# A change to a kernel

A Trainium2 kernel in Tile. Each change is traced through the code before it is run; then its result is given, and at the end why.

## The inputs

From the reference program:

~~~python
D_MODEL = 1024
BATCH = 1
SEQ = 1024
DEPTH = 1
DEC_BATCH = 1
DEC_SEQ = 32
PAST_LEN = 2048
CHUNK = 64
QBLK = 128
PE_DIM = 256
DA_HEADS = 4
DA_HD = 64
DA_VD = 2 * DA_HD
RT_HEADS = 4
RT_KD = 128
RT_VD = 128
D_FF = 2816
CONV_W = 3
N_BUCKETS = 32
MAX_DIST = 128
EPS = 1e-6
ROPE_BASE = 10000.0
DA_Q = DA_HEADS * 2 * DA_HD
DA_K = DA_HEADS * 2 * DA_HD
DA_V = DA_HEADS * DA_VD
RT_Q = RT_HEADS * RT_KD
RT_K = RT_HEADS * RT_KD
RT_V = RT_HEADS * RT_VD
RT_G = RT_HEADS * RT_VD
IN_WIDTHS = (DA_Q, DA_K, DA_V, RT_Q, RT_K, RT_V, RT_G, D_MODEL, D_MODEL)
D_IN = DA_Q + DA_K + DA_V + RT_Q + RT_K + RT_V + RT_G + 2 * D_MODEL
kernel_name = "diffattn_retention_parallel_streaming_encoder"
_first_inputs = setup_inputs
_narrow_inputs = setup_inputs
~~~

The reference program's inputs, by name, type and shape:

~~~text
x_prompt: float32 [1, 1024, 1024]
x_sample: float32 [1, 32, 1024]
p_prompt: float32 [1, 1, 1024, 256]
p_sample: float32 [1, 1, 32, 256]
cache_k: float32 [1, 1, 2048, 4, 128]
cache_v: float32 [1, 1, 2048, 4, 128]
state_ret: float32 [1, 1, 4, 128, 128]
state_conv: float32 [1, 1, 2, 2816]
rel_bias: float32 [32, 4]
g_mix: float32 [1, 1024]
w_in: float32 [1, 1024, 5632]
g_q: float32 [1, 64]
g_k: float32 [1, 64]
lam_q1: float32 [1, 64]
lam_k1: float32 [1, 64]
lam_q2: float32 [1, 64]
lam_k2: float32 [1, 64]
g_da: float32 [1, 128]
g_rt: float32 [1, 128]
w_bd: float32 [1, 512, 1024]
w_br: float32 [1, 512, 1024]
w_o: float32 [1, 1024, 1024]
g_ffn: float32 [1, 1024]
w_g: float32 [1, 1024, 2816]
w_u: float32 [1, 1024, 2816]
conv_w: float32 [1, 3, 2816]
conv_b: float32 [1, 2816]
w_d: float32 [1, 2816, 1024]
g_pe: float32 [1, 1024]
w_pe: float32 [1, 256, 1024]
w_pg: float32 [1, 1024, 1024]
~~~

## The kernel

This version passes the check below. Parts that the changes do not touch are left out, as marked.

~~~python
from contextlib import ExitStack
import numpy as np
import concourse.bass as bass
import concourse.tile as tile
from concourse import mybir
from concourse._compat import with_exitstack
F32 = mybir.dt.float32
F32R = mybir.dt.float32r
I32 = mybir.dt.int32
AF = mybir.ActivationFunctionType
ALU = mybir.AluOpType
AX = mybir.AxisListType
SEQ, DEC, D, PAST, FF, PED = 1024, 32, 1024, 2048, 2816, 256
T = SEQ + DEC
H = 4
KD = D // 128
NT = SEQ // 128
NF = FF // 128
NKT = PAST // 128
CW = 352
CHUNKS = [(i * CW, CW) for i in range(T // CW)]
EPS = 1e-6
LAM0 = 0.2
MAGIC = 1597463007.0
C_RM, C_F, C_V, C_MASK, C_J, C_JS = 0, 512, 576, 590, 846, 974
C_ID = C_JS + 64
NC_CONST = C_ID + 128
def _gamma(h):
    return 1.0 - 2.0 ** (-5.0 - h)
def _constants():
    c = np.zeros((128, NC_CONST), np.float64)
    i = np.arange(128)
    j = np.arange(256)
    c[:, C_MASK:C_MASK + 256] = np.where((i[:, None] < 64) & (j[None, :] >= 192), -1e30, 0.0)
    c[127 - i, C_J + i] = 1.0
    c[i, C_ID + i] = 1.0
# ... lines 37 to 40 left out
    for h in range(H):
        g = _gamma(h)
        c[:, C_RM + h * 128:C_RM + (h + 1) * 128] = np.where(
            i[None, :] >= i[:, None], g ** (-(i[:, None] + 1.0)) * scale, 0.0)
        c[:, C_V + h] = g ** (i + 1.0)
        c[:, C_V + 4 + h] = g ** (127.0 - i) * scale
# ... lines 47 to 52 left out
    inv = np.power(10000.0, -np.arange(64) / 64.0).astype(np.float32)
    ang = (inv[:, None] * pos[None, :]).astype(np.float64)
    rot = np.concatenate([np.cos(ang), np.sin(ang)], axis=0)
    rel = np.arange(-255, 128)
# ... lines 57 to 65 left out
def layer_kernel(ctx: ExitStack, tc: tile.TileContext, I, O):
    nc = tc.nc
    V, S, PE, G = nc.vector, nc.scalar, nc.tensor, nc.gpsimd
    def pool(name, bufs=1, stack=ctx, **kw):
        return stack.enter_context(tc.tile_pool(name=name, bufs=bufs, **kw))
# ... lines 71 to 79 left out
    d_xT = dram.tile([KD * 128, T], F32, name="d_xT")
    d_od = dram.tile([H * 128, T], F32, name="d_od")
    d_or = dram.tile([H * 128, T], F32, name="d_or")
    d_gt = dram.tile([2 * KD * 128, T], F32, name="d_gt")
    d_vs = dram.tile([DEC, H * 128], F32, name="d_vs")
    d_b = dram.tile([H, 384], F32, name="d_b")
    def load(out, in_):
        nc.sync.dma_start(out=out, in_=in_)
    def store(out, in_):
        G.dma_start(out=out, in_=in_)
    def gt(n=512):
        return pg.tile([128, 512], F32, name="gt", tag="g")[:, :n]
    def st(n=512):
        return ps_.tile([128, 512], F32, name="st", tag="s")[:, :n]
    def mt(n=512):
        return pm.tile([128, 512], F32, name="mt", tag="m")[:, :n]
    def mtile(n=512, dt=F32):
        return mp.tile([128, n], dt, name="mtile", tag="M", bufs=3)
    def etile():
        return mp.tile([128, CW], F32, name="etile", tag="E", bufs=3)
    def small(n, name="sm", bufs=6):
        return sp.tile([128, n], F32, name=name, tag=f"{name}{n}", bufs=bufs)
    def copy(out, in_):
        S.activation(out, in_, AF.Copy)
    def after(ins, other):
        tc.add_manual_dep(ins.ins, other.ins.name,
                          mybir.DependencyInfo(mybir.DependencyClass.NoSync, mybir.DependencyReason.DATA),
                          reason="order")
        return ins
    def rsqrt_steps(y, ss, n, scale, eps=EPS):
        v = small(n, "rsv", 2)
        t = small(n, "rst", 2)
        V.tensor_scalar(out=v, in0=ss, scalar1=scale, scalar2=eps, op0=ALU.mult, op1=ALU.add)
        yield
        V.tensor_scalar(out=y.bitcast(I32), in0=v.bitcast(I32), scalar1=-0.5, scalar2=MAGIC,
                        op0=ALU.mult, op1=ALU.add)
        yield
        for _ in range(3):
            V.scalar_tensor_tensor(out=t, in0=y, scalar=-0.5, in1=y, op0=ALU.mult, op1=ALU.mult)
            yield
            V.tensor_tensor(out=t, in0=t, in1=v, op=ALU.mult)
            yield
            V.scalar_tensor_tensor(out=y, in0=t, scalar=1.5, in1=y, op0=ALU.add, op1=ALU.mult)
            yield
    def rsqrt(y, ss, n, scale, eps=EPS):
        for _ in rsqrt_steps(y, ss, n, scale, eps):
            pass
    ident = const.tile([128, 128], F32, name="ident")
    S.dma_start(out=ident, in_=I["c_cst"][:, C_ID:C_ID + 128])
    gmix_raw = mtile()[0:8, 0:128]
    S.dma_start(out=gmix_raw, in_=I["g_mix"].rearrange("o (f p) -> (o f) p", p=128))
    ones = const.tile([128, 1], F32, name="ones")
    V.memset(ones, 1.0)
    convw = const.tile([128, 110], F32, name="convw")
    cvec = const.tile([128, 49], F32, name="cvec")
    convb = cvec[:, 0:22]
    gffn, gpe = cvec[:, 30:38], cvec[:, 38:46]
    gmix = const.tile([128, 8], F32, name="gmix")
    gda = const.tile([128, 3], F32, name="gda")
    g_da, g_rt, g_q = gda[:, 0:1], gda[:, 1:2], gda[:, 2:3]
    gm_ps = mt(8)
    PE.transpose(gm_ps, gmix_raw, ident[0:8, 0:8])
    V.tensor_copy(gmix, gm_ps)
    def vectors():
        vraw = mtile()
        S.dma_start(out=vraw[0:66, 0:128], in_=I["conv_w"].rearrange("o w (f p) -> (o w f) p", p=128))
        S.dma_start(out=vraw[66:110, 0:128], in_=I["state_conv"].rearrange("o b w (f p) -> (o b w f) p", p=128))
        S.dma_start(out=vraw[0:22, 128:256], in_=I["conv_b"].rearrange("o (f p) -> (o f) p", p=128))
        for n, nm in enumerate(("g_mix", "g_ffn", "g_pe")):
            S.dma_start(out=vraw[22 + 8 * n:30 + 8 * n, 128:256], in_=I[nm].rearrange("o (f p) -> (o f) p", p=128))
        S.dma_start(out=vraw[46:47, 128:256], in_=I["g_da"])
        S.dma_start(out=vraw[47:48, 128:256], in_=I["g_rt"])
        S.dma_start(out=vraw[48:49, 128:192], in_=I["g_q"])
        S.dma_start(out=vraw[48:49, 192:256], in_=I["g_q"])
# ... lines 154 to 157 left out
        V.tensor_copy(cvec, vps[:, 128:177])
        V.tensor_scalar(out=gda[:, 0:1], in0=cvec[:, 46:47], scalar1=1.0 - LAM0, scalar2=None, op0=ALU.mult)
        V.tensor_scalar(out=gda[:, 1:2], in0=cvec[:, 47:48], scalar1=0.5, scalar2=None, op0=ALU.mult)
        V.tensor_scalar(out=gda[:, 2:3], in0=cvec[:, 48:49], scalar1=0.125, scalar2=None, op0=ALU.mult)
    def load_w(pieces):
        raw = wp.tile([128, 1024], F32, name="wraw", tag="raw", bufs=2)
        for o, w, src in pieces:
            if len(src.shape) == 3:
                k = src.shape[1]
                load(raw.rearrange("p (k c) -> p k c", k=k)[:, :, o:o + w], src)
            else:
                load(raw[:, o:o + w], src)
        return raw
    def split_w(pieces, resident=False):
        raw = pieces if not isinstance(pieces, list) else load_w(pieces)
        parts = []
        if resident:
            res = [ap_.tile([128, 1024], F32R, name="wres", tag="A", bufs=16) for _ in range(2)]
        for i in range(2):
            if resident:
                hi, lo = (x[:, i * 512:(i + 1) * 512] for x in res)
            else:
                hi = wp.tile([128, 512], F32R, name="whi", tag="hi", bufs=6)
                lo = wp.tile([128, 512], F32R, name="wlo", tag="lo", bufs=6)
            r = raw[:, i * 512:(i + 1) * 512]
            S.activation(hi, r, AF.Copy)
            V.tensor_tensor(out=lo, in0=r, in1=hi.bitcast(F32), op=ALU.subtract)
            parts.append((hi, lo))
        return lambda c0, n: tuple(x[:, c0 % 512:c0 % 512 + n] for x in parts[c0 // 512])
    def w_unit(w, cols, kt=KD, late_split=False):
        halves = []
        for h0 in range(0, kt, 4):
            pcs, o = [], 0
            for c0, wd in cols:
                pcs.append((o, wd, w[h0 * 128:(h0 + 4) * 128, c0:c0 + wd].rearrange("(k p) c -> p k c", p=128)))
                o += wd
            halves.append(load_w(pcs) if late_split else split_w(pcs))
        if late_split:
            return halves
        return w_get(halves)
    def w_get(halves):
        return lambda k: halves[k // 4]((k % 4) * 256, 256)
    def w_col(w, c0):
        p = split_w([(0, 128, w[:, c0:c0 + 128].rearrange("(k p) c -> p k c", p=128))])
        return lambda k: p(k * 128, 128)
    def mm3(ps, ws, xs, first=True, last=True):
        n = len(ws)
        for i in range(n):
            (wh, wl), (xh, xl) = ws[i], xs[i]
            PE.matmul(ps, wh, xh, start=first and i == 0, stop=False)
            PE.matmul(ps, wh, xl, start=False, stop=False)
            PE.matmul(ps, wl, xh, start=False, stop=last and i == n - 1)
    def split_x(hi, lo, src, scale=None):
        if scale is None:
            S.activation(hi, src, AF.Copy)
            V.tensor_tensor(out=lo, in0=src, in1=hi.bitcast(F32), op=ALU.subtract)
        else:
            S.activation(hi, src, AF.Copy, scale=scale)
            V.scalar_tensor_tensor(out=lo, in0=src, scalar=scale, in1=hi.bitcast(F32),
                                   op0=ALU.mult, op1=ALU.subtract)
    def fm(get, j, xs, c0, n, out_pool=None):
        ps = gt(n)
        ks = range(len(xs))
        mm3(ps, [tuple(a[:, j * 128:(j + 1) * 128] for a in get(k)) for k in ks],
            [tuple(a[:, c0:c0 + n] for a in xs[k]) for k in ks])
        return ps
    def act_pair(pl, tag, bufs):
        return tuple(pl.tile([128, T], F32R, name="apair", tag=tag, bufs=bufs) for _ in range(2))
    def bcast_rows(dst, r):
        for b0 in range(0, T, 512):
            n = min(512, T - b0)
            ps = mt()
            for o in range(0, n, 128):
                k = min(128, n - o)
                t = (b0 + o) // 128
                PE.matmul(ps[:, o:o + k], r[0:k, t:t + 1].to_broadcast([k, 128]), ident[0:k, 0:k],
                          start=True, stop=True)
            V.tensor_copy(dst[:, b0:b0 + n], ps[:, :n])
    rstd_b = const.tile([128, T], F32, name="rstd_b")
    w_in = I["w_in"][0]
    A = [act_pair(ap_, "A", 16) for _ in range(KD)]
    def gate_unit(u):
        get = w_unit(w_in, [(3584 + u * 256, 256)])
        for j in range(2):
            for c0, n in CHUNKS:
                ps = fm(get, j, A, c0, n)
                z = etile()
                V.tensor_tensor(out=z[:, :n], in0=ps, in1=rstd_b[:, c0:c0 + n], op=ALU.mult)
                S.activation(z[:, :n], z[:, :n], AF.Tanh, scale=0.5)
                r0 = (u * 2 + j) * 128
                store(d_gt[r0:r0 + 128, c0:c0 + n], z[:, :n])
    with ExitStack() as p1s:
        p1 = pool("p1", stack=p1s)
        def ftile(dt=F32):
            return p1.tile([128, T], dt, name="ft", tag="F", bufs=6)
        def ztile():
            return p1.tile([128, 8, 128], F32, name="zt", tag="Z", bufs=3)
        def vtile():
            return p1.tile([128, 8, 128], F32, name="vt", tag="V", bufs=3)
        def ptile(dt=F32):
            return p1.tile([128, 1024], dt, name="pt", tag="P", bufs=3)
        def otile():
            return p1.tile([128, 8, 128], F32, name="ot", tag="O", bufs=1)
        asam = p1.tile([128, KD, 64], F32R, name="asam")
        ssx = const.tile([128, 9], F32, name="ssx")
        V.memset(ssx, 1.0)
        rstd = const.tile([128, 9], F32, name="rstd")
        def tok(t):
            return 128 if t < 8 else 32
        def qk_weights(h, late_split=False):
            return w_unit(w_in, [(h * 128, 128), (512 + h * 128, 128)], late_split=late_split)
        xts = []
        for t in range(9):
            xt = vtile().rearrange("p a b -> p (a b)") if 3 <= t < 6 else ptile()
            load(xt[0:tok(t), :], I["x_prompt"][0, t * 128:(t + 1) * 128, :] if t < 8 else I["x_sample"][0])
            xts.append(xt)
            if t == 1:
                qk0_raw = qk_weights(0, True)
        steps = []
        nst = 0
        def step():
            if steps:
                next(steps.pop(0)[0], None)
        with tc.manual_schedule(engines={mybir.EngineType.DVE}):
            for gi, grp in enumerate([[0], [1], [2, 3], [4, 5], [6, 7], [8]]):
                if gi == 1:
                    qk0 = w_get([split_w(r) for r in qk0_raw])
                for t in grp:
                    n = tok(t)
                    junk = otile().rearrange("p a b -> p (a b)")
                    S.activation(junk[0:n, :], xts[t][0:n, :], AF.Square, accum_out=ssx[0:n, t:t + 1])
                w = sum(tok(t) for t in grp)
                c0 = grp[0] * 128
                for k0 in range(0, KD, 4):
                    nst += 1
                    stg = vtile().rearrange("p a b -> p (a b)") if 6 < nst <= 9 else ftile()
                    xs = stg[:, 0:4 * w].rearrange("p (k c) -> p k c", k=4)
                    for k1 in range(0, 4, 2):
                        ps = st(2 * w)
                        for kk in range(2):
                            k = k0 + k1 + kk
                            for i, t in enumerate(grp):
                                n = tok(t)
                                PE.transpose(ps[:, kk * w + i * 128:kk * w + i * 128 + n],
                                             xts[t][0:n, k * 128:(k + 1) * 128], ident[0:n, 0:n])
                        copy(stg[:, k1 * w:(k1 + 2) * w], ps)
                        for kk in range(2):
                            k = k0 + k1 + kk
                            x1 = stg[:, (k1 + kk) * w:(k1 + kk + 1) * w]
                            hi, lo = A[k][0][:, c0:c0 + w], A[k][1][:, c0:c0 + w]
                            if kk and gi >= 3:
                                S.activation(hi, x1, AF.Copy, scale=gmix[:, k:k + 1])
                            else:
                                V.tensor_scalar(out=hi, in0=x1, scalar1=gmix[:, k:k + 1], scalar2=None, op0=ALU.mult)
                            step()
                            V.scalar_tensor_tensor(out=lo, in0=x1, scalar=gmix[:, k:k + 1], in1=hi.bitcast(F32),
                                                   op0=ALU.mult, op1=ALU.subtract)
                            step()
                    store(d_xT[k0 * 128:(k0 + 4) * 128, c0:c0 + w].rearrange("(k p) c -> p k c", p=128), xs)
                if gi in (1, 2, 3, 5):
                    a, b = {1: (0, 2), 2: (2, 4), 3: (4, 6), 5: (6, 9)}[gi]
                    steps += list(zip([rsqrt_steps(rstd[:, a:b], ssx[:, a:b], b - a, 1.0 / D)] * 12, range(12)))
            while steps:
                step()
        for k in range(KD):
            for i in range(2):
                G.tensor_copy(asam[:, k, 32 * i:32 * i + 32], A[k][i][:, SEQ:T].bitcast(F32))
        cst = p1.tile([128, C_MASK], F32, name="cst")
        cosr = p1.tile([128, T], F32, name="cosr")
        sinr = p1.tile([128, T], F32, name="sinr")
        def rotary_tables():
            load(cst, I["c_cst"][:, 0:C_MASK])
            for i in range(2):
                load(cosr[64 * i:64 * i + 64, :], I["c_rot"][0:64, :])
                load(sinr[64 * i:64 * i + 64, :], I["c_rot"][64:128, :])
            bcast_rows(rstd_b, rstd)
            V.tensor_tensor(out=cosr, in0=cosr, in1=rstd_b, op=ALU.mult)
            V.tensor_tensor(out=sinr[0:64, :], in0=sinr[0:64, :], in1=rstd_b[0:64, :], op=ALU.mult)
            V.scalar_tensor_tensor(out=sinr[64:128, :], in0=sinr[64:128, :], scalar=-1.0, in1=rstd_b[64:128, :],
                                   op0=ALU.mult, op1=ALU.mult)
            V.scalar_tensor_tensor(out=sgn, in0=cst[:, C_V + 13:C_V + 14], scalar=nlam,
                                   in1=cst[:, C_V + 12:C_V + 13], op0=ALU.mult, op1=ALU.add)
        gk = p1.tile([128, 64], F32, name="gk")
        S.dma_start(out=gk, in_=I["g_k"].to_broadcast([128, 64]))
        lam2 = p1.tile([128, 2], F32, name="lam2")
        nlam = p1.tile([128, 1], F32, name="nlam")
        sgn = p1.tile([128, 1], F32, name="sgn")
        rb = p1.tile([32, 4], F32, name="rb")
        bias = p1.tile([128, H, 256], F32, name="bias")
        bias_s = p1.tile([128, 2, 160], F32, name="bias_s")
        def small_tables():
            lamv = mtile()[:, 0:256].rearrange("p (a b) -> p a b", a=4)
            for i, nm in enumerate(("lam_q1", "lam_k1", "lam_q2", "lam_k2")):
                load(lamv[:, i, :], I[nm].to_broadcast([128, 64]))
            lamp = mtile()[:, 0:128].rearrange("p (a b) -> p a b", a=2)
            V.tensor_tensor(out=lamp, in0=lamv[:, 0:4:2, :], in1=lamv[:, 1:4:2, :], op=ALU.mult)
            V.tensor_reduce(out=lam2, in_=lamp, axis=AX.X, op=ALU.add)
            S.activation(lam2, lam2, AF.Exp)
            V.tensor_tensor(out=nlam, in0=lam2[:, 1:2], in1=lam2[:, 0:1], op=ALU.subtract)
            V.tensor_scalar(out=nlam, in0=nlam, scalar1=-LAM0, scalar2=None, op0=ALU.add)
            load(rb, I["rel_bias"])
            hot = mtile()
            load(hot[0:32, 0:384], I["c_hot"])
            bps = mt()
            PE.matmul(bps[0:4, 0:384], rb, hot[0:32, 0:384], start=True, stop=True)
            bsb = mtile()
            V.tensor_copy(bsb[0:4, 0:384], bps[0:4, 0:384])
            load(d_b, bsb[0:4, 0:384])
            bc = mtile()
            load(bc[:, 0:C_ID - C_MASK], I["c_cst"][:, C_MASK:C_ID])
            for h in range(H):
                hank = mtile()
                load(hank[:, 0:256], bass.AP(tensor=d_b.tensor, offset=d_b.offset + 384 * h, ap=[[1, 128], [1, 256]]))
                bp = mt()
                PE.matmul(bp[:, 0:256], bc[:, C_J - C_MASK:C_J - C_MASK + 128], hank[:, 0:256], start=True, stop=True)
                V.tensor_tensor(out=bias[:, h, :], in0=bp[:, 0:256], in1=bc[:, 0:256], op=ALU.add)
                PE.matmul(bp[0:64, 256:416], bc[:, C_JS - C_MASK:C_JS - C_MASK + 64], hank[:, 0:160], start=True, stop=True)
                o = 64 * (h % 2)
                V.tensor_copy(bias_s[o:o + 64, h // 2, :], bp[0:64, 256:416])
        qs = p1.tile([128, H, 128], F32R, name="qs")
# ... lines 378 to 380 left out
        ks_h = p1.tile([128, H, 32], F32R, name="ks_h")
        ks_l = p1.tile([128, H, 32], F32R, name="ks_l")
        vrs = p1.tile([32, H, 128], F32, name="vrs")
        def tok_unit(get, evac):
            for t in range(9):
                n = 128 if t < 8 else 32
                ps = gt(256)
                if t < 8:
                    mm3(ps, [tuple(a[:, t * 128:t * 128 + n] for a in A[k]) for k in range(KD)],
                        [get(k) for k in range(KD)])
                    evac(t, ps)
                    continue
                for k in range(KD):
                    for i, w in enumerate(get(k)):
                        PE.matmul(ps[0:64, :], asam[:, k, :], w, start=k == 0 and i == 0, stop=k == KD - 1 and i == 1)
                z = mtile()
                copy(z[0:32, 0:256], ps[32:64, :])
                V.tensor_tensor(out=z[0:32, 0:256], in0=ps[0:32, :], in1=z[0:32, 0:256], op=ALU.add)
                evac(t, z[0:32, 0:256])
# ... lines 400 to 402 left out
        def qk_unit(h):
            z = [ztile(), ztile()]
            zs = p1.tile([32, 2, 128], F32, name="zs", tag="zs", bufs=1)
            def evac(t, ps):
                if t < 8:
                    for i in range(2):
                        S.activation(z[i][:, t, :], ps[:, i * 128:i * 128 + 128], AF.Copy, scale=rstd[:, t:t + 1])
                else:
                    S.activation(zs, ps.rearrange("p (a b) -> p a b", a=2), AF.Copy, scale=rstd[0:32, 8:9])
            tok_unit(qk0 if h == 0 else qk_weights(h), evac)
            ss = small(36, "ssq", 2)
            V.memset(ss, 1.0)
            r = small(36, "rq", 2)
            for i in range(2):
                sq = ztile()
                V.tensor_tensor(out=sq, in0=z[i], in1=z[i], op=ALU.mult)
                V.tensor_reduce(out=ss[:, i * 16:i * 16 + 16], in_=sq.rearrange("p t (m d) -> p (t m) d", m=2),
                                axis=AX.X, op=ALU.add)
            sq = mtile()
            V.tensor_tensor(out=sq[0:32, 0:256], in0=zs.rearrange("p a b -> p (a b)"),
                            in1=zs.rearrange("p a b -> p (a b)"), op=ALU.mult)
            V.tensor_reduce(out=ss[0:32, 32:36], in_=sq[0:32, 0:256].rearrange("p (a d) -> p a d", d=64),
                            axis=AX.X, op=ALU.add)
            rsqrt(r, ss, 36, 1.0 / 64)
            for i in range(2):
                zz = z[i].rearrange("p t (m d) -> p (t m) d", m=2)
                V.tensor_tensor(out=zz, in0=zz, in1=r[:, i * 16:i * 16 + 16].unsqueeze(2).to_broadcast([128, 16, 64]),
                                op=ALU.mult)
            zz = z[1].rearrange("p t (m d) -> p (t m) d", m=2)
            V.tensor_tensor(out=zz, in0=zz, in1=gk.unsqueeze(1).to_broadcast([128, 16, 64]), op=ALU.mult)
            zz = zs.rearrange("p a (m d) -> p (a m) d", m=2)
            V.tensor_tensor(out=zz, in0=zz, in1=r[0:32, 32:36].unsqueeze(2).to_broadcast([32, 4, 64]), op=ALU.mult)
            zz = zs[:, 1, :].rearrange("p (m d) -> p m d", m=2)
            V.tensor_tensor(out=zz, in0=zz, in1=gk[0:32, :].unsqueeze(1).to_broadcast([32, 2, 64]), op=ALU.mult)
            store(O["k_prompt"][0, 0, :, h, :].rearrange("(t p) d -> p t d", p=128), z[1])
            store(O["k_sample"][0, 0, :, h, :], zs[:, 1, :])
            zqk[h] = (z, zs)
        def qk_prep(h):
            z, zs = zqk.pop(h)
            a1, a2, kh1, kh2, kl1, kl2 = (ftile(F32R) for _ in range(6))
            for b in range(2):
                cs = slice(b * 512, b * 512 + 512)
                ps = st()
                for i in range(4):
                    ins = PE.transpose(ps[:, i * 128:i * 128 + 128], z[0][:, b * 4 + i, :], ident)
                    if last_s:
                        after(ins, last_s[-1])
                for a, o, x in ((a1, 0, 64), (a2, 64, 0)):
                    S.activation(a[o:o + 64, cs], ps[o:o + 64, :], AF.Copy, scale=g_q[o:o + 64])
                    V.scalar_tensor_tensor(out=a[x:x + 64, cs], in0=ps[o:o + 64, :], scalar=g_q[o:o + 64],
                                           in1=a[o:o + 64, cs].bitcast(F32), op0=ALU.mult, op1=ALU.subtract)
                ps = st()
                for i in range(4):
                    ins = PE.transpose(ps[:, i * 128:i * 128 + 128], z[1][:, b * 4 + i, :], ident)
                    if last_s:
                        after(ins, last_s[-1])
                for kh, kl, o, x in ((kh1, kl1, 0, 64), (kh2, kl2, 64, 0)):
                    copy(kh[o:o + 64, cs], ps[o:o + 64, :])
                    copy(kh[x:x + 64, cs], ps[o:o + 64, :])
                    for y in (o, x):
                        V.tensor_tensor(out=kl[y:y + 64, cs], in0=ps[o:o + 64, :],
                                        in1=kh[o:o + 64, cs].bitcast(F32), op=ALU.subtract)
            ps = mt()
            PE.transpose(ps[:, 0:32], zs[:, 0, :], ident[0:32, 0:32])
            PE.transpose(ps[:, 32:64], zs[:, 1, :], ident[0:32, 0:32])
            for o in (0, 64):
                q, ql = slice(o // 2, o // 2 + 32), slice(64 + o // 2, 96 + o // 2)
                S.activation(qs[o:o + 64, h, q], ps[o:o + 64, 0:32], AF.Copy, scale=g_q[o:o + 64])
                V.scalar_tensor_tensor(out=qs[o:o + 64, h, ql], in0=ps[o:o + 64, 0:32], scalar=g_q[o:o + 64],
                                       in1=qs[o:o + 64, h, q].bitcast(F32), op0=ALU.mult, op1=ALU.subtract)
            split_x(ks_h[:, h, :], ks_l[:, h, :], ps[:, 32:64])
            akt[h] = ((a1, kh1, kl1), (a2, kh2, kl2))
        vts = {}
        def v_unit(c0, hp, outs):
            v2 = [vtile(), vtile()]
            def evac(t, ps):
                if t < 8:
                    for i in range(2):
                        S.activation(v2[i][:, t, :], ps[:, i * 128:i * 128 + 128], AF.Copy, scale=rstd[:, t:t + 1])
                else:
                    dst = vrs[:, 2 * hp:2 * hp + 2, :].rearrange("p a b -> p (a b)") if not outs else ps
                    V.tensor_scalar(out=dst, in0=ps, scalar1=rstd[0:32, 8:9], scalar2=None, op0=ALU.mult)
                    if outs:
                        store(O["v_sample"][0, 0, :, 2 * hp:2 * hp + 2, :].rearrange("p h d -> p (h d)"), ps)
                        store(d_vs[:, hp * 256:hp * 256 + 256], ps)
            tok_unit(w_unit(w_in, [(c0 + hp * 256, 256)]), evac)
            for i in range(2):
                vts[2 * hp + i] = v2[i]
                if outs:
                    store(O["v_prompt"][0, 0, :, 2 * hp + i, :].rearrange("(t p) d -> p t d", p=128), v2[i])
        def out_ss(n):
            ss = small(n, "ssn", 2)
            V.memset(ss, 1.0)
            return ss
        def out_evac(dst, src, ss, scale=1.0):
            S.activation(dst, src, AF.Square, scale=scale, accum_out=ss)
            S.activation(dst, src, AF.Copy, scale=scale)
        def head_norm(o3, ss, n):
            np_ = o3.shape[0]
            r = small(n, "rn", 2)
            rsqrt(r, ss, n, 1.0 / 128)
            V.tensor_tensor(out=o3, in0=o3, in1=r[0:np_, :].unsqueeze(2).to_broadcast([np_, n, 128]), op=ALU.mult)
# ... lines 505 to 569 left out
        def att_sample(hp):
# ... lines 571 to 648 left out
            ot = mtile()
            S.activation(ot[:, 0:64], ps[:, 0:64], AF.Copy, scale=g_da)
            store(d_od[256 * hp:256 * hp + 256, SEQ:T].rearrange("(h p) q -> p h q", p=128),
                  ot[:, 0:64].rearrange("p (h q) -> p h q", h=2))
        qkr = {}
        sgr = {}
        def qkr_unit(h):
            get = w_unit(w_in, [(1536 + h * 128, 128), (2048 + h * 128, 128)])
            out = [ftile(), ftile()]
            for j in range(2):
                for c0, n in CHUNKS:
                    ps = fm(get, j, A, c0, n)
                    cs = slice(c0, c0 + n)
                    t1, t2 = etile(), etile()
                    V.tensor_tensor(out=t1[:, :n], in0=ps, in1=cosr[:, cs], op=ALU.mult)
                    V.tensor_tensor(out=t2[0:64, :n], in0=ps[64:128, :], in1=sinr[64:128, cs], op=ALU.mult)
                    V.tensor_tensor(out=t2[64:128, :n], in0=ps[0:64, :], in1=sinr[0:64, cs], op=ALU.mult)
                    G.tensor_tensor(out=out[j][:, cs], in0=t1[:, :n], in1=t2[:, :n], op=ALU.add)
            qkr[h] = out
        def gr_unit(hp):
            get = w_unit(w_in, [(3072 + hp * 256, 256)])
            for j in range(2):
                g = ftile()
                for c0, n in CHUNKS:
                    ps = fm(get, j, A, c0, n)
                    z, t = etile(), etile()
                    V.tensor_tensor(out=z[:, :n], in0=ps, in1=rstd_b[:, c0:c0 + n], op=ALU.mult)
                    S.activation(t[:, :n], z[:, :n], AF.Tanh, scale=0.5)
                    V.scalar_tensor_tensor(out=g[:, c0:c0 + n], in0=t[:, :n], scalar=1.0, in1=z[:, :n],
                                           op0=ALU.add, op1=ALU.mult)
                sgr[2 * hp + j] = g
        def ret(h):
# ... lines 681 to 689 left out
            os_ = p1.tile([32, 1, 128], F32, name="os_", tag="os_", bufs=1)
            rm = cst[:, C_RM + h * 128:C_RM + h * 128 + 128]
            for b in range(2):
                ps = st()
                for i in range(4):
                    c = (b * 4 + i) * 128
                    PE.transpose(ps[:, i * 128:i * 128 + 128], k[:, c:c + 128], ident)
                S.activation(kt[:, b * 4:b * 4 + 4, :].rearrange("p a b -> p (a b)"), ps, AF.Copy,
                             scale=cst[:, C_V + 4 + h:C_V + 5 + h])
            for b in range(2):
# ... lines 700 to 702 left out
                for i in range(4):
# ... lines 704 to 706 left out
                    else:
                        V.scalar_tensor_tensor(out=sall[:, c, :], in0=sall[:, c - 1, :], scalar=float(gam ** 128),
                                               in1=ps[:, i * 128:i * 128 + 128], op0=ALU.mult, op1=ALU.add)
            store(O["ret_prompt"][0, 0, h], sall[:, 7, :])
            for b in range(2):
                ps = st()
# ... lines 713 to 719 left out
                for i in range(4):
# ... lines 721 to 723 left out
                    if c:
                        PE.matmul(po[:, i * 128:i * 128 + 128], q[:, c * 128:c * 128 + 128], sall[:, c - 1, :],
                                  start=False, stop=True)
                for i in range(4):
                    out_evac(o[:, b * 4 + i, :], po[:, i * 128:i * 128 + 128], oss[:, b * 4 + i:b * 4 + i + 1], gq)
# ... lines 729 to 732 left out
            ks = mtile()
            S.activation(ks[0:32, 0:128], ps[0:32, 0:128], AF.Copy, scale=cst[0:32, C_V + 8 + h:C_V + 9 + h])
            PE.matmul(ps[0:32, 128:160], k[:, SEQ:T], q[:, SEQ:T], start=True, stop=True)
            V.tensor_tensor(out=ks[0:32, 128:160], in0=ps[0:32, 128:160], in1=rm[0:32, 0:32], op=ALU.mult)
            PE.matmul(ps[:, 256:384], ks[0:32, 0:128], vrs[:, h, :], start=True, stop=True)
            sn = small(128, "sn", 1)
            V.scalar_tensor_tensor(out=sn, in0=s0, scalar=float(gam ** 32), in1=ps[:, 256:384], op0=ALU.mult, op1=ALU.add)
            store(O["ret_sample"][0, 0, h], sn)
            po = mt(128)
            PE.matmul(po[0:32, :], ks[0:32, 128:160], vrs[:, h, :], start=True, stop=False)
            PE.matmul(po[0:32, :], q[:, SEQ:T], s0, start=False, stop=True)
            out_evac(os_[:, 0, :], po[0:32, :], oss[0:32, 8:9], gq[0:32])
            orr = small(9, "rn", 2)
            rsqrt(orr, oss, 9, 1.0 / 128)
            V.tensor_tensor(out=o, in0=o, in1=orr[:, 0:8].unsqueeze(2).to_broadcast([128, 8, 128]), op=ALU.mult)
            V.tensor_scalar(out=os_[:, 0, :], in0=os_[:, 0, :], scalar1=orr[0:32, 8:9], scalar2=None, op0=ALU.mult)
            for b in range(3):
                ps = mt()
                if b < 2:
                    n = 512
                    for i in range(4):
                        PE.transpose(ps[:, i * 128:i * 128 + 128], o[:, b * 4 + i, :], ident)
                else:
                    n = 32
                    PE.transpose(ps[:, 0:32], os_[:, 0, :], ident[0:32, 0:32])
                ot = mtile()
                V.scalar_tensor_tensor(out=ot[:, :n], in0=ps[:, :n], scalar=g_rt, in1=g[:, b * 512:b * 512 + n],
                                       op0=ALU.mult, op1=ALU.mult)
                store(d_or[h * 128:(h + 1) * 128, b * 512:b * 512 + n], ot[:, :n])
        vectors()
        qk_unit(0)
        qk_prep(0)
        small_tables()
        v_unit(1024, 0, True)
        rotary_tables()
        att(0)
        gate_unit(0)
        qk_unit(1)
        qk_prep(1)
        gate_unit(1)
        qk_unit(2)
        att(1)
        qk_prep(2)
        v_unit(1024, 1, True)
        qk_unit(3)
        att(2)
        gate_unit(2)
        qk_prep(3)
        gate_unit(3)
        att(3)
        v_unit(2560, 0, False)
        gate_unit(4)
        att_sample(0)
        gr_unit(0)
        qkr_unit(0)
        ret(0)
        qkr_unit(1)
        att_sample(1)
        ret(1)
        v_unit(2560, 1, False)
        gr_unit(1)
        qkr_unit(2)
        ret(2)
        qkr_unit(3)
        gate_unit(5)
        ret(3)
        gate_unit(6)
    lp = pool("late")
    def late(tag, dt=F32, n=T):
        return lp.tile([128, n], dt, name="lt" + tag, tag=tag, bufs={"Fo": 9, "Ho": 8, "Y": 4}[tag],
                       padded_shape=[128, 1060])
    on = [0]
    def o_tile():
        on[0] += 1
        return late("Fo" if on[0] <= 9 else "Ho", F32R)
    outs = {}
    for nm, src in (("d", d_od), ("r", d_or)):
        for h in range(H):
            hi, lo = o_tile(), o_tile()
            raw = late("Y")
            load(raw, src[h * 128:(h + 1) * 128, :])
            split_x(hi, lo, raw)
            outs[nm, h] = (hi, lo)
    for u in range(7, 8):
        gate_unit(u)
    xd = [outs["d", h] for h in range(H)]
    xr = [outs["r", h] for h in range(H)]
    mix = [tuple(ap_.tile([128, T], F32R, name="mix", tag="A", bufs=16) for _ in range(2)) for _ in range(KD)]
    for u in range(4):
        gd = w_unit(I["w_bd"][0], [(u * 256, 256)], 4)
        gr = w_unit(I["w_br"][0], [(u * 256, 256)], 4)
        for j in range(2):
            m = u * 2 + j
            td, tr = late("Y"), late("Y")
            load(td, d_gt[m * 128:(m + 1) * 128, :])
            load(tr, d_gt[(KD + m) * 128:(KD + m + 1) * 128, :])
            for c0, n in CHUNKS:
                cs = slice(c0, c0 + n)
                pd = fm(gd, j, xd, c0, n)
                pr = fm(gr, j, xr, c0, n)
                t1, t2 = etile(), etile()
                V.scalar_tensor_tensor(out=t1[:, :n], in0=td[:, cs], scalar=1.0, in1=pd, op0=ALU.add, op1=ALU.mult)
                V.scalar_tensor_tensor(out=t2[:, :n], in0=tr[:, cs], scalar=1.0, in1=pr, op0=ALU.add, op1=ALU.mult)
                V.tensor_tensor(out=t1[:, :n], in0=t1[:, :n], in1=t2[:, :n], op=ALU.add)
                split_x(mix[m][0][:, cs], mix[m][1][:, cs], t1[:, :n])
    def norm_of(hs):
        pass
    hT = []
    facc = None
    f = []
    def sq_add(acc, src, m):
        if acc is None:
            acc = late("Y")
            S.activation(acc, src, AF.Square)
            return acc
        sq = late("Y")
        S.activation(sq, src, AF.Square)
        (V if m >= KD - 2 else G).tensor_tensor(out=acc, in0=acc, in1=sq, op=ALU.add)
        return acc
    def rms_rows(acc):
        ps = mt(16)
        ss = small(9, "ss9", 1)
        V.memset(ss, 1.0)
        for t in range(9):
            n = 128 if t < 8 else 32
            PE.matmul(ps[0:n, t:t + 1], acc[:, t * 128:t * 128 + n], ones, start=True, stop=True)
        V.tensor_copy(ss[:, 0:8], ps[:, 0:8])
        V.tensor_copy(ss[0:32, 8:9], ps[0:32, 8:9])
        r = small(9, "r9", 1)
        rsqrt(r, ss, 9, 1.0 / D)
        rb_ = late("Y")
        bcast_rows(rb_, r)
        return rb_
    def f_pair(n):
        return [("Fo" if 2 * n + i < 9 else "A") for i in range(2)]
    def f_tiles(m):
        r = []
        for tg in f_pair(m):
            if tg == "A":
                r.append(ap_.tile([128, T], F32R, name="fA", tag="A", bufs=16))
            else:
                r.append(late("Fo", F32R))
        return tuple(r)
    for u in range(4):
        get = w_unit(I["w_o"][0], [(u * 256, 256)])
        for j in range(2):
            m = u * 2 + j
            xT = late("Y")
            load(xT, d_xT[m * 128:(m + 1) * 128, :])
            hm = late("Ho")
            for c0, n in CHUNKS:
                cs = slice(c0, c0 + n)
                ps = fm(get, j, mix, c0, n)
                V.scalar_tensor_tensor(out=hm[:, cs], in0=ps, scalar=0.5, in1=xT[:, cs], op0=ALU.mult, op1=ALU.add)
            hT.append(hm)
            facc = sq_add(facc, hm, m)
    for m in range(KD):
        fp = f_tiles(m)
        split_x(fp[0], fp[1], hT[m], gffn[:, m:m + 1])
        f.append(fp)
    rb1 = rms_rows(facc)
    cout = const.tile([128, 4, NF], F32, name="cout")
    NB = NF // 2
    sd = {}
    def up(b):
        for j in range(2):
            ft = 2 * b + j
            gg = w_col(I["w_g"][0], ft * 128)
            gu = w_col(I["w_u"][0], ft * 128)
            g = late("Y", n=1060)
            V.memset(g[:, 0:2], 0.0)
            V.tensor_copy(g[:, 1026:1028], convw[:, 66 + ft:110:NF])
            for c0, n in CHUNKS:
                ps = fm(gg, 0, f, c0, n)
                e = min(c0 + n, SEQ)
                V.tensor_tensor(out=g[:, c0 + 2:e + 2], in0=ps[:, 0:e - c0], in1=rb1[:, c0:e], op=ALU.mult)
                if c0 + n > SEQ:
                    V.tensor_tensor(out=g[:, 1028:1060], in0=ps[:, SEQ - c0:n], in1=rb1[:, SEQ:T], op=ALU.mult)
            V.tensor_copy(cout[:, 0:2, ft], g[:, 1024:1026])
            V.tensor_copy(cout[:, 2:4, ft], g[:, 1058:1060])
# ... lines 913 to 922 left out
            hi, lo = (ap_.tile([128, T], F32R, name="sA", tag="A", bufs=16) for _ in range(2))
            for c0, n in CHUNKS:
                ps = fm(gu, 0, f, c0, n)
                e = min(c0 + n, SEQ)
                s = etile()
                V.tensor_tensor(out=s[:, 0:e - c0], in0=ps[:, 0:e - c0], in1=y[:, c0:e], op=ALU.mult)
                if c0 + n > SEQ:
                    V.tensor_tensor(out=s[:, SEQ - c0:n], in0=ps[:, SEQ - c0:n], in1=y[:, 1026:1058], op=ALU.mult)
                split_x(hi[:, c0:c0 + n], lo[:, c0:c0 + n], s[:, :n])
            sd[ft] = (hi, lo)
    def down_weights(b):
        return [split_w([(0, 1024, I["w_d"][0, r0:r0 + 128, :])]) for r0 in (2 * b * 128, 2 * b * 128 + 128)]
    def down(b, fin=None, wd=None):
        wd = wd or down_weights(b)
        xs = [sd.pop(2 * b), sd.pop(2 * b + 1)]
        for m in range(KD):
            for c0, n in CHUNKS:
                ps = gt(n)
                mm3(ps, [wd[j](m * 128, 128) for j in range(2)],
                    [tuple(a[:, c0:c0 + n] for a in xs[j]) for j in range(2)])
                V.tensor_tensor(out=hT[m][:, c0:c0 + n], in0=hT[m][:, c0:c0 + n], in1=ps, op=ALU.add)
            if fin:
                fin(m)
    up(0)
    for b in range(1, NB):
        up(b)
        down(b - 1)
    ps = mt()
    PE.transpose(ps[0:88, 0:128], cout.rearrange("p a f -> p (a f)"), ident)
    ct = mtile()
    V.tensor_copy(ct[0:88, 0:128], ps[0:88, 0:128])
    store(O["conv_prompt"].rearrange("o b w (f p) -> (o b w f) p", p=128), ct[0:44, 0:128])
    store(O["conv_sample"].rearrange("o b w (f p) -> (o b w f) p", p=128), ct[44:88, 0:128])
    f2 = []
    acc2 = [None]
    def fin(m):
        fp = f_tiles(m)
        split_x(fp[0], fp[1], hT[m], gpe[:, m:m + 1])
        f2.append(fp)
        acc2[0] = sq_add(acc2[0], hT[m], m)
    pT = [tuple(ap_.tile([128, T], F32R, name="pT", tag="A", bufs=16) for _ in range(2)) for _ in range(2)]
    wd_last = down_weights(NB - 1)
    for b in range(3):
        w = 512 if b < 2 else 32
        pr = late("Y")[:, 0:1024].rearrange("p (a c) -> p a c", a=4)
        if b < 2:
            load(pr, I["p_prompt"][0, 0, b * 512:(b + 1) * 512, :].rearrange("(a p) c -> p a c", p=128))
        else:
            load(pr[0:32, 0, :], I["p_sample"][0, 0])
        for k in range(2):
            ps = st()
            for i in range(0, w, 128):
                n = min(128, w)
                PE.transpose(ps[:, i:i + n], pr[0:n, i // 128, k * 128:(k + 1) * 128], ident[0:n, 0:n])
            split_x(pT[k][0][:, b * 512:b * 512 + w], pT[k][1][:, b * 512:b * 512 + w], ps[:, :w])
    wpe = [split_w([(0, 1024, I["w_pe"][0, k * 128:(k + 1) * 128, :])], True) for k in range(2)]
    down(NB - 1, fin, wd_last)
    rb2 = rms_rows(acc2[0])
    for u in range(4):
        get = w_unit(I["w_pg"][0], [(u * 256, 256)])
        for j in range(2):
            m = u * 2 + j
            for c0, n in CHUNKS:
                cs = slice(c0, c0 + n)
                pp = st(n)
                mm3(pp, [wpe[k](m * 128, 128) for k in range(2)],
                    [tuple(a[:, cs] for a in pT[k]) for k in range(2)])
                pq = fm(get, j, f2, c0, n)
                z = etile()
                V.tensor_tensor(out=z[:, :n], in0=pq, in1=rb2[:, cs], op=ALU.mult)
                S.activation(z[:, :n], z[:, :n], AF.Tanh, scale=0.5)
                V.scalar_tensor_tensor(out=z[:, :n], in0=z[:, :n], scalar=1.0, in1=pp, op0=ALU.add, op1=ALU.mult)
                V.scalar_tensor_tensor(out=hT[m][:, cs], in0=z[:, :n], scalar=0.5, in1=hT[m][:, cs],
                                       op0=ALU.mult, op1=ALU.add)
            for b in range(3):
# ... lines 998 to 1000 left out
                for i in range(nt):
                    t = b * 4 + i
                    n = 128 if t < 8 else 32
                    PE.transpose(ps[0:n, i * 128:i * 128 + 128], hT[m][:, t * 128:t * 128 + n], ident)
                if b < 2:
                    copy(yt, ps)
                    store(O["y_prompt"][0, b * 512:(b + 1) * 512, m * 128:(m + 1) * 128].rearrange(
                        "(a p) f -> p a f", p=128), yt.rearrange("p (a f) -> p a f", a=4))
                else:
                    copy(yt[0:32, 0:128], ps[0:32, 0:128])
                    store(O["y_sample"][0, :, m * 128:(m + 1) * 128], yt[0:32, 0:128])
_INS = ["x_prompt", "x_sample", "p_prompt", "p_sample", "cache_k", "cache_v", "state_ret", "state_conv",
        "rel_bias", "g_mix", "w_in", "g_q", "g_k", "lam_q1", "lam_k1", "lam_q2", "lam_k2", "g_da", "g_rt",
        "w_bd", "w_br", "w_o", "g_ffn", "w_g", "w_u", "conv_w", "conv_b", "w_d", "g_pe", "w_pe", "w_pg"]
_OUTS = [("y_prompt", (1, SEQ, D)), ("y_sample", (1, DEC, D)),
# ... lines 1016 to 1019 left out
def kernel(**inputs):
    import concourse.bacc as _bacc
    from concourse.bass_utils import run_bass_kernel_spmd as _run
    nc = _bacc.Bacc("TRN2", target_bir_lowering=False, num_devices=1)
    arrays, ins, outs = {}, {}, {}
    vals = [(n, np.ascontiguousarray(inputs[n])) for n in _INS]
    vals += list(zip(("c_cst", "c_rot", "c_hot"), _constants()))
    for name, a in vals:
        arrays[f"in_{name}"] = a
        ins[name] = nc.dram_tensor(f"in_{name}", a.shape, mybir.dt.from_np(a.dtype), kind="ExternalInput").ap()
    for name, shape in _OUTS:
        outs[name] = nc.dram_tensor(f"out_{name}", shape, F32, kind="ExternalOutput").ap()
# ... lines 1032 to 1036 left out
~~~

## The check

Each version is built for the chip and then run in the instruction-level simulator with its race detector on. The run must end, and the outputs must be finite and agree with the reference within bounds. A version can fail by a data race, a semaphore race, a deadlock, NaN or inf, wrong values, a read of memory that it has not written, or a refusal by the build. The simulator fills memory that was never written with NaN and refuses most reads of bytes that still belong to an earlier tile. Tile gives a tile its slot at its first write; tiles of one tag take their slots in the order in which the code first writes them, while other ready work may be reordered; a deadlock over slots is found when the kernel is built.

## Change 1, to the kernel above

~~~diff
--- before.py
+++ after.py
@@ -100,7 +100,7 @@
     def small(n, name="sm", bufs=6):
         return sp.tile([128, n], F32, name=name, tag=f"{name}{n}", bufs=bufs)
     def copy(out, in_):
-        S.activation(out, in_, AF.Copy)
+        return S.activation(out, in_, AF.Copy)
     def after(ins, other):
         tc.add_manual_dep(ins.ins, other.ins.name,
                           mybir.DependencyInfo(mybir.DependencyClass.NoSync, mybir.DependencyReason.DATA),
@@ -271,7 +271,7 @@
             xt = vtile().rearrange("p a b -> p (a b)") if 3 <= t < 6 else ptile()
             load(xt[0:tok(t), :], I["x_prompt"][0, t * 128:(t + 1) * 128, :] if t < 8 else I["x_sample"][0])
             xts.append(xt)
-            if t == 1:
+            if t == 0:
                 qk0_raw = qk_weights(0, True)
         steps = []
         nst = 0
@@ -279,20 +279,23 @@
             if steps:
                 next(steps.pop(0)[0], None)
         with tc.manual_schedule(engines={mybir.EngineType.DVE}):
-            for gi, grp in enumerate([[0], [1], [2, 3], [4, 5], [6, 7], [8]]):
+            for gi, grp in enumerate([[0], [1], [2], [3], [4, 5], [6, 7], [8]]):
                 if gi == 1:
                     qk0 = w_get([split_w(r) for r in qk0_raw])
                 for t in grp:
                     n = tok(t)
                     junk = otile().rearrange("p a b -> p (a b)")
-                    S.activation(junk[0:n, :], xts[t][0:n, :], AF.Square, accum_out=ssx[0:n, t:t + 1])
+                    sq = S.activation(junk[0:n, :], xts[t][0:n, :], AF.Square, accum_out=ssx[0:n, t:t + 1])
+                    if gi:
+                        after(sq, last_copy)
                 w = sum(tok(t) for t in grp)
                 c0 = grp[0] * 128
-                for k0 in range(0, KD, 4):
+                kn = 4 if w > 128 else 8
+                for k0 in range(0, KD, kn):
                     nst += 1
-                    stg = vtile().rearrange("p a b -> p (a b)") if 6 < nst <= 9 else ftile()
-                    xs = stg[:, 0:4 * w].rearrange("p (k c) -> p k c", k=4)
-                    for k1 in range(0, 4, 2):
+                    stg = vtile().rearrange("p a b -> p (a b)") if nst > 6 else ftile()
+                    xs = stg[:, 0:kn * w].rearrange("p (k c) -> p k c", k=kn)
+                    for k1 in range(0, kn, 2):
                         ps = st(2 * w)
                         for kk in range(2):
                             k = k0 + k1 + kk
@@ -300,22 +303,24 @@
                                 n = tok(t)
                                 PE.transpose(ps[:, kk * w + i * 128:kk * w + i * 128 + n],
                                              xts[t][0:n, k * 128:(k + 1) * 128], ident[0:n, 0:n])
-                        copy(stg[:, k1 * w:(k1 + 2) * w], ps)
+                        last_copy = copy(stg[:, k1 * w:(k1 + 2) * w], ps)
                         for kk in range(2):
                             k = k0 + k1 + kk
                             x1 = stg[:, (k1 + kk) * w:(k1 + kk + 1) * w]
                             hi, lo = A[k][0][:, c0:c0 + w], A[k][1][:, c0:c0 + w]
-                            if kk and gi >= 3:
+                            if kk and c0 >= 512:
                                 S.activation(hi, x1, AF.Copy, scale=gmix[:, k:k + 1])
                             else:
                                 V.tensor_scalar(out=hi, in0=x1, scalar1=gmix[:, k:k + 1], scalar2=None, op0=ALU.mult)
                             step()
-                            V.scalar_tensor_tensor(out=lo, in0=x1, scalar=gmix[:, k:k + 1], in1=hi.bitcast(F32),
-                                                   op0=ALU.mult, op1=ALU.subtract)
+                            (G if k % 4 == 3 else V).scalar_tensor_tensor(
+                                out=lo, in0=x1, scalar=gmix[:, k:k + 1], in1=hi.bitcast(F32),
+                                op0=ALU.mult, op1=ALU.subtract)
                             step()
-                    store(d_xT[k0 * 128:(k0 + 4) * 128, c0:c0 + w].rearrange("(k p) c -> p k c", p=128), xs)
-                if gi in (1, 2, 3, 5):
-                    a, b = {1: (0, 2), 2: (2, 4), 3: (4, 6), 5: (6, 9)}[gi]
+                    S.dma_start(out=d_xT[k0 * 128:(k0 + kn) * 128, c0:c0 + w].rearrange("(k p) c -> p k c", p=128),
+                                in_=xs)
+                if gi in (1, 3, 4, 6):
+                    a, b = {1: (0, 2), 3: (2, 4), 4: (4, 6), 6: (6, 9)}[gi]
                     steps += list(zip([rsqrt_steps(rstd[:, a:b], ssx[:, a:b], b - a, 1.0 / D)] * 12, range(12)))
             while steps:
                 step()
@@ -765,30 +770,30 @@
         small_tables()
         v_unit(1024, 0, True)
         rotary_tables()
+        qk_unit(1)
         att(0)
         gate_unit(0)
-        qk_unit(1)
+        qk_unit(2)
         qk_prep(1)
-        gate_unit(1)
-        qk_unit(2)
         att(1)
         qk_prep(2)
         v_unit(1024, 1, True)
+        gate_unit(1)
         qk_unit(3)
         att(2)
         gate_unit(2)
         qk_prep(3)
         gate_unit(3)
         att(3)
-        v_unit(2560, 0, False)
         gate_unit(4)
         att_sample(0)
+        v_unit(2560, 0, False)
         gr_unit(0)
         qkr_unit(0)
         ret(0)
         qkr_unit(1)
+        ret(1)
         att_sample(1)
-        ret(1)
         v_unit(2560, 1, False)
         gr_unit(1)
         qkr_unit(2)
@@ -846,8 +851,10 @@
             S.activation(acc, src, AF.Square)
             return acc
         sq = late("Y")
-        S.activation(sq, src, AF.Square)
-        (V if m >= KD - 2 else G).tensor_tensor(out=acc, in0=acc, in1=sq, op=ALU.add)
+        for c0, n in CHUNKS if m == KD - 1 else [(0, T)]:
+            cs = slice(c0, c0 + n)
+            S.activation(sq[:, cs], src[:, cs], AF.Square)
+            (V if m >= KD - 2 else G).tensor_tensor(out=acc[:, cs], in0=acc[:, cs], in1=sq[:, cs], op=ALU.add)
         return acc
     def rms_rows(acc):
         ps = mt(16)
@@ -888,7 +895,9 @@
             facc = sq_add(facc, hm, m)
     for m in range(KD):
         fp = f_tiles(m)
-        split_x(fp[0], fp[1], hT[m], gffn[:, m:m + 1])
+        for c0, n in CHUNKS if m >= KD - 2 else [(0, T)]:
+            cs = slice(c0, c0 + n)
+            split_x(fp[0][:, cs], fp[1][:, cs], hT[m][:, cs], gffn[:, m:m + 1])
         f.append(fp)
     rb1 = rms_rows(facc)
     cout = const.tile([128, 4, NF], F32, name="cout")
@@ -957,9 +966,11 @@
     acc2 = [None]
     def fin(m):
         fp = f_tiles(m)
-        split_x(fp[0], fp[1], hT[m], gpe[:, m:m + 1])
+        acc2[0] = sq_add(acc2[0], hT[m], m)
+        for c0, n in CHUNKS if m == KD - 1 else [(0, T)]:
+            cs = slice(c0, c0 + n)
+            split_x(fp[0][:, cs], fp[1][:, cs], hT[m][:, cs], gpe[:, m:m + 1])
         f2.append(fp)
-        acc2[0] = sq_add(acc2[0], hT[m], m)
     pT = [tuple(ap_.tile([128, T], F32R, name="pT", tag="A", bufs=16) for _ in range(2)) for _ in range(2)]
     wd_last = down_weights(NB - 1)
     for b in range(3):
~~~

### Trace

1. Hunks in order.
   - `copy` returns its instruction.
   - `qk0_raw` is loaded after token tile 0 (tag raw, 2 slots).
   - The groups become [0],[1],[2],[3],[4,5],[6,7],[8]. Squares get an `after` edge to `last_copy`, `kn` is 8 or 4, and staging is F for nst 1..6 and V beyond.
   - The `hi` test becomes `c0 >= 512`, and every fourth `lo` moves to GpSimd.
   - The `d_xT` store moves to the ScalarE queue, and the rstd ranges are rekeyed.
   - The unit order changes: tags Z, zs, F, V, M, g, s, m.
   - `sq_add`, the `gffn` split and `fin` are cut into CHUNKS, and `fin` squares first.

2. `copy` returns what `S.activation` returns. Other callers ignore it. `after` reads `.ins` and `.ins.name`, as it already does for `PE.transpose`.

3. `qk0_raw` at t == 0: two raw tiles are written by sync loads and read at gi == 1. No other raw tile is requested earlier, so two slots suffice.

4. Group arithmetic.
   - gi 0..3: w = 128, kn = 8, one staging each, 8*128 = 1024 columns of a 1056-column F tile.
   - gi 4 and 5: w = 256, kn = 4, two stagings each, 1024 columns.
   - gi 6: w = 32, kn = 8, 256 columns.
   - So nst 1..4 are gi 0..3, 5 and 6 are gi 4 (c0 = 512), 7 and 8 are gi 5 (c0 = 768), and 9 is gi 6 (c0 = 1024).

   F receives six tiles for six slots, with no reuse in the loop. V tiles hold 8*128 = 1024, enough for nst 7 and 8.

5. Can V staging block? `xts[3..5]` occupy the three V slots. Tile 3 is last read in gi 3, tiles 4 and 5 in gi 4. nst 7 first writes in gi 5, when all three readers precede it in the code, so slots come free without needing later work.

   The P tag: loads of 6, 7, 8 wait for 0, 1, 2, whose readers are PE transposes and ScalarE squares. Neither depends on those loads.

6. Does the new edge close a cycle? `after(sq, last_copy)` points from a copy of group gi-1 to a square of group gi. At gi 0 it is skipped, so `last_copy` exists at gi 1. The copy needs transposes, an s slot and a staging slot; s slots are freed by copies and by nothing on DVE.

   DVE keeps code order, and its rsqrt steps need squares of groups already traced. For example, `ssx[:, 0:2]` is stepped in gi 2 and needs squares 0 and 1, which need at most the last copy of gi 0. Every edge runs forward in the code. The junk tile (O, 1 slot) passes in the same order. No cycle forms.

7. rstd ranges: gi 1 gives tokens 0..1, gi 3 gives 2..3 after squares 2 and 3, gi 4 gives 4..5, and gi 6 gives 6..8. Nine columns are covered. Each generator has 2 + 9 = 11 yields, so 12 `next` calls finish it. A group offers 16 steps, so two generators never interleave; `while steps` drains the last.

8. PSUM: `st(2 * w)` is at most 512 columns, one bank. For gi 6, ps has 64 columns and `kk*32 + 0 .. +32` fits. All of it is written before the copy.

9. The GpSimd `lo`: k = 3 and 7. Its inputs x1, gmix and `hi` are all SBUF, and so is its output; GpSimd's ban is on PSUM, as the Trainium skill's PSUM page says. `hi` at those k comes from DVE or, from c0 512 up, from ScalarE, under the same slice; Tile orders that. GpSimd already writes F32R in `asam`. Whether the builder accepts `scalar_tensor_tensor` on that engine is not denied by any stated rule: the Trainium skill does not name this form among GpSimd operations. A small doubt stays.

10. The `d_xT` store: plain F32 to F32, no cast or accumulate, which the Trainium skill's DMA page allows on the ScalarE queue. The rows are k0*128..(k0+kn)*128: for kn 8 all 1024 rows, for kn 4 two halves. The columns of the groups tile 0..1056. The later loads of `d_xT` are through the same tile, so Tile orders them after the stores.

11. Unit order, Z tag (3 slots). `qk_unit(1)` now precedes `att(0)`; `z` of head 0 was consumed by `qk_prep(0)`, so two slots go to head 1 and the third to its squares. `att` bodies are partly left out, but `att(1)` formerly ran with two Z slots held by head 2, the same load as `att(0)` now.

12. The sharp place: `qk_unit(2)` now stands before `qk_prep(1)`. Head 1 holds two Z slots and the only zs slot (`bufs=1`). `z[0]` of head 2 takes the third slot; `z[1]` must wait until `qk_prep(1)` has transposed head 1's z, which is later in the code. Is this a deadlock?

    `qk_prep(1)` asks for six F, s banks, and one m bank. `qk_unit(2)` asks for Z, zs, g, M, raw, hi, lo and small tags. These sets are disjoint, so no first write of `qk_prep(1)` stands behind a stuck first write of its own tag. Its F slots come from `akt[0]`, read by `att(0)`, earlier in the code. Its inputs are head 1's finished z and zs, and `last_s` from `att(0)`.

    So its instructions are ready work, which Tile may place ahead of the stalled evacuations. DVE is held to code order only inside the prologue block, which has ended. Once the transposes run, two Z slots and zs free, and `z[1]`, zs and the squares proceed. It closes by reordering, not by code order, making it the riskiest change.

13. After that: `att(1)` has `akt[1]`; `qk_prep(2)` consumes head 2; F is released by `att(1)`. `qk_unit(3)` finds Z empty. `gate_unit` covers 0..7 still, each after `rotary_tables` wrote `rstd_b`.

14. `v_unit(2560, 0)` moves after `att_sample(0)`. It sets `vts[0]` and `vts[1]` anew, whose attention readers are traced already, and writes `vrs` before `ret(0)`. `att_sample(0)` formerly ran after `v_unit(2560, 0)`, with two V slots taken; now fewer are held. `att_sample(1)` after `ret(1)` has two fewer F and no head 1 values outstanding. Its unseen lines previously ran after `v_unit(2560, 0)` too, so they cannot need attention's `vts[0..1]`.

15. Chunked tail: CHUNKS is (0,352),(352,352),(704,352), total 1056. In `sq_add` at m = 7 each slice of sq is written then read; acc was wholly written at m = 0 and updated in full to m = 6. The chunked `split_x` fills fp[0] and fp[1] entirely for m = 6, 7, and in `fin` for m = 7. Squaring before splitting changes neither value, as both only read `hT[m]`; the Y, Fo and A tags keep their own first-write orders.

16. Weighing: no index, coverage or unordered access fault appeared. What remains is step 12's inversion, closed by disjoint tags and ready work being reordered, and step 9's GpSimd form. The riskiest new access is the first write of `z[1]` for head 2, closed by the transposes in `qk_prep(1)`, which need no tag of `qk_unit(2)`. A pass is expected, with a build-time slot deadlock as the main alternative.

Verdict before the run: it passes the check (chance of passing: 77 in 100).

### Result

The version was refused by the build.

~~~text
ValueError: I-168: Engine Pool is invalid for TensorScalarPtr instruction. Must be DVE. A scalar_tensor_tensor runs only on the Vector engine (DVE), and the compiler refuses the program. Use nc.vector.scalar_tensor_tensor
  line 1044, in kernel: layer_kernel(tc, ins, outs)
  line 316, in layer_kernel: (G if k % 4 == 3 else V).scalar_tensor_tensor(
~~~

## Trying a fix

Step 9 left this as its doubt. I-168 rejects Pool for TensorScalarPtr: line 316 gives scalar_tensor_tensor to G where k % 4 == 3, that is k = 3 and 7. The repair issues this lo on the Vector engine. No other printed scalar_tensor_tensor runs on G; its tensor_tensor calls differ.

~~~diff
--- before.py
+++ after.py
@@ -314,5 +314,5 @@
                                 V.tensor_scalar(out=hi, in0=x1, scalar1=gmix[:, k:k + 1], scalar2=None, op0=ALU.mult)
                             step()
-                            (G if k % 4 == 3 else V).scalar_tensor_tensor(
+                            V.scalar_tensor_tensor(
                                 out=lo, in0=x1, scalar=gmix[:, k:k + 1], in1=hi.bitcast(F32),
                                 op0=ALU.mult, op1=ALU.subtract)
~~~

Every lo then has the engine that the message demands, with unchanged operands. The two returned DVE writes per group stand in code order after their hi, need only copies already traced, and add no tile. The build refusal may have hidden a slot deadlock: z[1] of head 2 waits for qk_prep(1), later in the code. Its transposes need other tags and are ready after att(0), so a pass remains likelier. Chance of passing: 80 in 100.

The patched version passed the check.

The run confirms that, with the `lo` call back on `V`, the build accepts the kernel and the whole check passes; the patched version was not run on a chip. The patch cures the refusal and gives up the change's GpSimd share of the `lo` writes. "need only copies already traced" is too narrow: these writes also read `hi`, which `S.activation` writes at those k once `c0 >= 512`. The pass shows no slot deadlock. That the transposes of `qk_prep(1)` are ready after `att(0)` rests on left-out lines of `att`.

## Why change 1 failed

The engine alone is refused, whatever the schedule: operands, memory and order play no part. The rule that decides the case comes from the message: "A scalar_tensor_tensor runs only on the Vector engine (DVE)". In the kernel before the change every printed `scalar_tensor_tensor` is called on `V`, which is what kept these lines legal.

On a chip. The build refuses this version, so no program exists and nothing reaches a chip.

The trace in hindsight. Step 9 went wrong. It reached the exact line, then wrote "Whether the builder accepts `scalar_tensor_tensor` on that engine is not denied by any stated rule" and left "A small doubt". Operand memory (no PSUM) was checked and the lack of a prohibition was taken as near permission; that the engine accepts the form was never established. The printed code gave a hint: `G` is printed there only with `tensor_copy`, `tensor_tensor` and `dma_start`. Step 16 then named the slot inversion as the main alternative and put the engine question behind it, though a refusal of the engine needs no particular schedule.

Step 12's inversion of `qk_unit(2)` and `qk_prep(1)` is in the patched version too, since the patch touches only the `lo` call; it did not deadlock there. Step 13's "Z empty" at `qk_unit(3)` agrees with the printed code. Step 14's "two fewer F" at `att_sample(1)` is likely one short: besides the two tiles of `qkr[1]`, head 1's `g` tile, kept in `sgr` by `gr_unit(0)`, is also an `ftile()`. Its use in `ret(1)` rests partly on left-out lines, but if it ends there, three fewer are held. The slip errs on the safe side and has no part in the refusal.

To carry over. When a change moves an instruction from VectorE to GpSimd, check that the engine accepts that instruction form, not only that its operands avoid PSUM; `scalar_tensor_tensor` is refused there.
